# A change to a kernel

A Trainium2 kernel in Tile. Each change is traced through the code before it is run; then its result is given, and at the end why.

## The inputs

From the reference program:

~~~python
D_MODEL = 1024
BATCH = 1
SEQ = 2048
DEPTH = 2
DEC_BATCH = 1
DEC_SEQ = 512
PAST_LEN = 128
HEAD_DIM = 64
N_HEADS = D_MODEL // HEAD_DIM
N_KV_HEADS = N_HEADS // 4
GROUP = N_HEADS // N_KV_HEADS
ATTN_WIDTH = N_HEADS * HEAD_DIM
KV_WIDTH = N_KV_HEADS * HEAD_DIM
ATTN_IN_WIDTH = 2 * ATTN_WIDTH + 2 * KV_WIDTH
WINDOW = 128
BLOCK = 128
NUM_BUCKETS = 32
MAX_DISTANCE = 128
N_FGROUPS = 4
FGROUP_CH = D_MODEL // N_FGROUPS
FOURIER_WIDTH = D_MODEL
RMS_EPS = 1e-6
N_MIXERS = 2
N_ATTN_LAYERS = (DEPTH + 1) // 2
N_FOURIER_LAYERS = DEPTH // 2
kernel_name = "hybrid_window_gqa_fnet_encoder"
_drawn_inputs = setup_inputs
def setup_inputs(seed: int = 0) -> dict:
    key = jax.random.key(seed)
    ks = jax.random.split(key, 12)
    f32 = jnp.float32
    return {
        "x_prompt": jax.random.normal(ks[0], (BATCH, SEQ, D_MODEL), f32),
        "x_sample": jax.random.normal(ks[1], (DEC_BATCH, DEC_SEQ, D_MODEL), f32),
        "rel_bias": 0.5 * jax.random.normal(ks[2], (NUM_BUCKETS, N_HEADS), f32),
        "attn_norm": 1.0 + 0.02 * jax.random.normal(ks[3], (N_ATTN_LAYERS, D_MODEL), f32),
        "attn_w_in": jax.random.normal(ks[4], (N_ATTN_LAYERS, D_MODEL, ATTN_IN_WIDTH), f32) * D_MODEL ** -0.5,
        "attn_w_out": jax.random.normal(ks[5], (N_ATTN_LAYERS, ATTN_WIDTH, D_MODEL), f32) * ATTN_WIDTH ** -0.5,
        "attn_sink": 0.5 * jax.random.normal(ks[6], (N_ATTN_LAYERS, N_HEADS), f32),
        "fourier_norm": 1.0 + 0.02 * jax.random.normal(ks[7], (N_FOURIER_LAYERS, D_MODEL), f32),
        "fourier_w_gate": jax.random.normal(ks[8], (N_FOURIER_LAYERS, D_MODEL, FOURIER_WIDTH), f32) * D_MODEL ** -0.5,
        "fourier_w_out": jax.random.normal(ks[9], (N_FOURIER_LAYERS, FOURIER_WIDTH, D_MODEL), f32) * FOURIER_WIDTH ** -0.5,
        "final_norm": 1.0 + 0.02 * jax.random.normal(ks[10], (D_MODEL,), f32),
    }
def setup_inputs(seed=0):
    import zlib
    import numpy as np
    out = dict(_drawn_inputs(seed))
    spreads = {}
    factors = {'attn_norm': 8.0, 'attn_sink': 8.0, 'fourier_norm': 36.032, 'final_norm': 8.532}
    for name, (base, spread) in spreads.items():
        noise = np.random.default_rng([zlib.crc32(name.encode()), seed]).standard_normal(out[name].shape)
        drawn = base * np.exp(spread * noise) if base else spread * noise
        out[name] = __import__('jax').numpy.asarray(drawn.astype(out[name].dtype))
    for name, factor in factors.items():
        out[name] = (out[name] * factor).astype(out[name].dtype)
    return out
~~~

## The kernel

This version passes the check below. Parts that the changes do not touch are left out, as marked.

~~~python
import math
from collections import namedtuple
from contextlib import ExitStack
import concourse.bass as bass
from concourse import mybir
from concourse.masks import make_identity
from concourse._compat import with_exitstack
F32 = mybir.dt.float32
F32R = mybir.dt.float32r
BF16 = mybir.dt.bfloat16
I32 = mybir.dt.int32
AF = mybir.ActivationFunctionType
# ... lines 13 to 18 stand in the diff
SEQ = 2048
DEC = 512
T = SEQ + DEC
KD = D // P
# ... lines 23 to 27 left out
LINE = 512
LATE = (8, 9)
AGAIN = (0, 10, 11, 12)
CH = 512
CHUNKS = [(2048, SEQ, T), (0, 0, SEQ), (512, 0, SEQ), (1024, 0, SEQ), (1536, 0, SEQ)]
# ... lines 33 to 37 left out
):
    nc = tc.nc
    PE, ACT, DVE, POOL, SP = nc.tensor, nc.scalar, nc.vector, nc.gpsimd, nc.sync
    cpool = ctx.enter_context(tc.tile_pool(name="cpool", bufs=1))
    main = ctx.enter_context(tc.tile_pool(name="main", bufs=1))
    xp = ctx.enter_context(tc.tile_pool(name="xp", bufs=1))
    wstack = ctx.enter_context(ExitStack())
# ... lines 45 to 51 stand in the diff
    POOL.memset(mhalf, -0.5)
    g0s = cpool.tile([P, KD], F32, name="g0s")
    x1d = dram.tile([T, D], F32, name="x1d")
    s2d = [dram.tile([n, D], F32, name=f"s2d{i}") for i, n in enumerate((SEQ, DEC))]
# ... lines 56 to 64 left out
    def bank(name):
        if turning:
            return two_banks(name)[:, 0]
        return banks[-1].tile([P, 512], F32, tag="bank", name=name)
    turning = []
    def two_banks(name):
        return turning[0].tile([P, 2, 512], F32, tag="two", name=name)
# ... lines 72 to 87 left out
        return main.tile(shape, dtype, align_bytes=LINE, tag="hT", bufs=8, name=name)
    def inv_rms(ss, n, name, place=lambda ins: None):
        inv = main.tile([P, 8], F32, tag="inv", bufs=2, name=name)
# ... lines 91 to 93 left out
    def matmul3(out, a, b, start, stop, more=False, behind=None):
        for i, j in ((0, 0), (0, 1), (1, 0)):
            ins = pe(PE.matmul(out, a[i], b[j], start=start and i + j == 0, stop=stop and i == 1, skip_group_check=more))
            after(ins, behind)
        return ins
    def fetch_w(n, name, late=None):
        w32 = stage[late is not None or n > 19 or n in (6, 7, 18, 19)](f"w32{name}")
        load = SP.dma_start(w32, w_in[n] if n < 20 else w_out[(n - 20) // 4, (n - 20) % 4])
        if late:
            after(load, late)
        last_fetch[0] = load
        return w32
    def load_w(c, n, name, lo_engine=None, late=None, w32=None):
# ... lines 107 to 126 left out
        if late or n not in LATE + AGAIN:
# ... lines 128 to 130 left out
    def after(ins, anchor):
        if anchor is not None:
            tc.add_manual_dep(ins.ins, anchor.ins.name, ISSUE, reason="issue order")
    def seq(engine, ins):
        after(ins, chain.get(engine))
        chain[engine] = ins
        return ins
    def pe(ins):
        return seq(PE, ins) if PE in chain else ins
# ... lines 140 to 146 stand in the diff
                tok, lo_t, hi_t = CHUNKS[c]
                nt = min(640, hi_t - tok) // P
                ss = main.tile([P, 8], F32, tag="ss", bufs=2, name=f"ss{c}")
                xs = []
                def one(i):
# ... lines 152 to 157 left out
                    while len(xs) < min(nt, i + (2 if c > 1 else 1)):
                        t = len(xs)
                        xs.append(xtile([P, D], F32, f"xs{c}_{t}"))
                        after(SP.dma_start(xs[t], x[tok + t * P : tok + (t + 1) * P, :]), last_exp[0] or last_x[0])
# ... lines 162 to 181 stand in the diff
                n = min(640, hi_t - tok)
                hs, halo = [], []
                for k in range(KD):
                    if invb is None:
# ... lines 186 to 204 left out
                    if n > CH:
# ... lines 206 to 210 left out
                        )
# ... lines 212 to 221 stand in the diff
                    turned = PE.transpose(gp, g0r, ident[:KD, :KD])
                    after(turned, warm)
                elif i > WARM // 2:
# ... lines 225 to 251 left out
            def bias_rows():
# ... lines 253 to 259 left out
                ohr = ap.tile([33, 512], F32R, tag="tmp", bufs=2, name="ohr")
# ... lines 261 to 267 stand in the diff
                DVE.tensor_copy(brow, bp[:NH])
                POOL.dma_start(rowd, brow)
                sk = ap.tile([P, NH], F32, tag="sk", name="sk")
# ... lines 271 to 279 stand in the diff
            kall = ap.tile([P, 4, 2, 768], F32R, align_bytes=LINE, name="kwin")
            kwin = [kall[:, g] for g in range(4)]
            vblk = {}
            last_exp, last_evac, last_mul, last_lo = [None], [None], [None], [None]
            def scaled(ps, invb, name):
                if invb is not None:
                    DVE.tensor_tensor(ps, ps, invb[:, :CH], ALU.mult)
                return ps
            def kv_proj(c, hs, halo, norms=None, early=None):
# ... lines 289 to 305 left out
                wk = early or [load_w(c, 8 + t, f"k{c}_{t}", DVE) for t in range(2)]
                def wslice(w, k, c0, n):
                    hi, lo = w[k // 4]
                    ks = slice((k % 4) * 256 + c0, (k % 4) * 256 + c0 + n)
# ... lines 310 to 321 stand in the diff
                    ACT.copy(kh, ps)
                wv = []
                if norms is not None:
                    wv.append(load_w(c, 10, f"v{c}_0", DVE))
                    steps = norms()
# ... lines 327 to 331 left out
                else:
                    for t in range(2):
                        evac_k(t, kps[t], n, own0 + P)
                wv += [load_w(c, 10 + t, f"v{c}_{t}", DVE) for t in range(len(wv), 2)]
                blocks = [(hs, own0 + i * P, (tok + own0) // P + i) for i in range(n // P)]
                if halo:
# ... lines 338 to 351 stand in the diff
                        sc = 0.5
                        if inv is not None:
# ... lines 354 to 356 left out
                        DVE.scalar_tensor_tensor(v[:, :, 1, :], vp, sc, f32(v[:, :, 0, :]), ALU.mult, ALU.subtract)
                        vblk[b] = v
                if norms is not None:
# ... lines 360 to 411 stand in the diff
                st = {}
                def start(behind=None):
                    bt = ap.tile([P, 2, 386], F32, tag="bias", bufs=2, name=f"b{c}_{p}")
                    load = SP.dma_start(
# ... lines 416 to 423 left out
                def sinks():
# ... lines 425 to 429 left out
                    elif not c:
                        after(ends, last_inv[0])
                def span(b):
                    gb = tok // P + b
# ... lines 434 to 459 stand in the diff
                        scale=1.0, scalar=3.0e38, op0=ALU.add, op1=ALU.min, accum_out=s[:, 386:387],
                    ))
                def exps(b, j):
                    e0, e1 = edges(b)
                    s = st[b, j]
                    last_exp[0] = seq(ACT, ACT.activation(
                        s[:, e0:e1], s[:, e0:e1], AF.Exp, bias=s[:, 386:387], scale=-1.0, accum_out=s[:, 387:388]
                    ))
                def divide(b, j, act):
# ... lines 469 to 476 left out
                    else:
                        seq(DVE, DVE.tensor_scalar(s[:, ks], s[:, ks], den, None, ALU.mult, ALU.add, accum_out=s[:, 386:387]))
                def transp(b, second):
                    gb, k0, k1 = span(b)
# ... lines 481 to 490 stand in the diff
                                rows = slice(64 * h, 64 * h + 64)
                                pe(PE.transpose(
                                    ps[h][:, kb, j, :], ss[j][rows, 1 + kb * P : 1 + (kb + 1) * P], ident[rows, rows]
# ... lines 494 to 533 stand in the diff
                        up = seq(ACT, ACT.copy(hi, o))
                        low = eng.tensor_tensor(lo, o, f32(hi), ALU.subtract)
                        if eng is DVE:
# ... lines 537 to 540 left out
                def width(b):
                    gb, k0, k1 = span(b)
                    return k1 - k0
# ... lines 544 to 563 stand in the diff
                    if place is None:
                        place = main.tile([P, 512], F32, tag="xr", bufs=3, name=f"xr{c}_{half}_{i}")
                    load = load_q.dma_start(place, x[tok + i * P : tok + (i + 1) * P, half * 512 : half * 512 + 512])
# ... lines 567 to 571 left out
                    t = ap.tile([P, 6, 512], F32, align_bytes=LINE, tag="pt", bufs=1, name=f"xrl{c}")
# ... lines 573 to 575 left out
                def evac(half):
                    if inner and half == 0:
                        places()
                    for i in range(4):
                        if inner:
# ... lines 581 to 597 stand in the diff
                    cs = slice(i * 256, i * 256 + 256)
                    after(POOL.tensor_tensor(out[:, cs], a[:, cs], b[:, cs], op), last_lo[0])
            def gate_sums(k):
                rows = []
                def load():
                    for r in (2 * k, 2 * k + 1):
                        t = xtile([P, 2, 512], F32, f"w32g{r}")
                        src = w_gate[:, r // 2, :, (r % 2) * 512 : (r % 2) * 512 + 512]
                        after(SP.dma_start(t, src.rearrange("h p c -> p h c")), last_exp[0])
                        rows.append(t)
# ... lines 608 to 625 left out
                def load():
                    for r in (k, k + 4):
                        t = xtile([P, 2, 512], F32, f"w32e{r}")
                        src = w_fout[:, r // 2, :, (r % 2) * 512 : (r % 2) * 512 + 512]
                        after(SP.dma_start(t, src.rearrange("h p c -> p h c")), last_exp[0])
                        rows.append(t)
# ... lines 632 to 639 left out
                def split(dst, row, half):
                    src = rows[row][:, half]
                    t = xtile([P, 2, 512], F32R, f"e{k}_{row}{half}")
                    seq(ACT, ACT.copy(t[:, 0], src))
                    pieces(t[:, 1], src, f32(t[:, 0]), ALU.subtract)
                    stores.append((f32(dst), f32(t)))
# ... lines 646 to 697 left out
            for c in range(len(CHUNKS)):
# ... lines 699 to 704 left out
                if c:
                    invb0 = kv_proj(c, hs, halo)
                else:
                    invb0 = kv_proj(c, hs, halo, first_norms, early)
                rowd, sk = bias
# ... lines 710 to 737 stand in the diff
                        if i == 24:
                            norm_steps = stats(c + 1)
# ... lines 740 to 746 stand in the diff
                        AHEAD[i]()
                    if c == 0 and i % 8 == 3 and 1 <= i // 8 < 3:
                        load_w(0, LATE[i // 8 - 1], f"late{i // 8}", late=last_exp[0])
                for n in range(17):
                    new = (at[n // 2], 2 * (n % 2)) if n < 16 else None
                    old = (at[(n - 1) // 2], 2 * ((n - 1) % 2)) if n else None
                    order = older = ()
                    if new:
                        order = sorted((new[1], new[1] + 1), key=new[0].width)
# ... lines 756 to 824 stand in the diff
                        op[i]()
                        op[i] = lambda: None
                tail = op
            return tail
# ... lines 829 to 835 stand in the diff
                return fp.tile(shape, dtype, align_bytes=LINE, tag="L", bufs=20, name=name)
            def right(shape, dtype, name):
                return zp.tile(shape, dtype, align_bytes=LINE, tag="R", bufs=16, name=name)
# ... lines 839 to 841 left out
            def split(t, src, lo_engine=DVE, place=lambda key, ins: ins):
                place("act", ACT.copy(t[:, 0], src))
                for cs in (slice(0, 256), slice(256, 512)) if lo_engine is POOL else (slice(0, 512),):
                    place("dve", lo_engine.tensor_tensor(t[:, 1, cs], src[:, cs], f32(t[:, 0, cs]), ALU.subtract))
                return t[:, 0], t[:, 1]
# ... lines 847 to 883 left out
                def __init__(self, n, ts):
                    self.n, self.ts, self.x, self.ps, self.A, self.F, self.S = n, ts, [None, None], {}, {}, {}, {}
                    self.zs = [None, None]
                def load(self, i, queue=SP):
                    t = self.ts[i]
                    self.x[i] = xtile([P, D], F32, f"x1_{t}")
                    queue.dma_start(self.x[i], x1d[t * P : (t + 1) * P, :])
# ... lines 891 to 926 left out
                def parts(self, i):
                    self.S[i] = split(left([P, 2, 512], F32R, f"S{i}_{self.n}"), self.F[i])
# ... lines 929 to 989 left out
            def gates(pr, hooks):
# ... lines 991 to 993 left out
                X = psum2.tile([P, 512], F32, tag="acc", name=f"X{n}")
# ... lines 995 to 998 left out
                    th = main.tile([P, 512], F32, tag="xr", bufs=3, name=f"gt{pr.ts[i]}_{half}")
# ... lines 1000 to 1084 left out
            for i, s in enumerate(tail):
# ... lines 1086 to 1090 left out
                if i in (8, 10):
                    pairs[1].norms((8, 10).index(i) ^ 1)
                if 1 <= i < 9:
                    w, k = split_steps[i - 1]
# ... lines 1095 to 1100 stand in the diff
            def turns1(pr):
# ... lines 1102 to 1161 left out
            gfb = fp.tile([P, D], F32, tag="gb", bufs=1, name="gfb")
# ... lines 1163 to 1242 left out
                def scaled():
                    ins = placed("dve", DVE.scalar_tensor_tensor(x2, x2, inv[:, 0:1], gfb, ALU.mult, ALU.mult))
                    after(ins, last_b[0])
                    after(SP.dma_start(out_rows(r), x2), last_read[0])
# ... lines 1247 to 1274 left out
            class Outs:
                def __init__(self, k1, us):
                    self.n, self.us, self.ps, self.A, self.F, self.S, self.x2 = k1, us, {}, {}, {}, {}, None
                def load(self):
                    self.x2 = [residual(r) for u, r in self.us]
# ... lines 1280 to 1320 left out
                def rest(self):
                    self.halve(3)
                    self.own(1, 1)
                def products(self, hooks, last=False):
# ... lines 1325 to 1347 left out
                    X = psum2.tile([P, 512], F32, tag="acc", name=f"Xo{self.n}")
# ... lines 1349 to 1362 left out
                    else:
                        ya, yb = zt("ya"), zt("yb")
                        weighed = DVE.tensor_tensor(ya, xa, gfb, ALU.mult)
# ... lines 1366 to 1398 left out
                    inv = main.tile([P, 8], F32, tag="inv", bufs=2, name="invl")
# ... lines 1400 to 1443 left out
                def get():
                    s2s.extend(gated(name, r, place) for r, place in zip(tiles, s2_places))
# ... lines 1446 to 1508 left out
            A, S = ALU.add, ALU.subtract
# ... lines 1510 to 1521 left out
            turning.append(es.enter_context(tc.tile_pool(name="psum4", bufs=2, space=PSUM, reuse_waits="tile")))
# ... lines 1523 to 1560 left out
                t = main.tile([P, 512], F32, tag="xr", bufs=3, name=name)
# ... lines 1562 to 1635 left out
    half, exact = 16, 8
# ... lines 1637 to 1646 left out
    def parts(a):
        m, e = np.frexp(a)
        hi = np.ldexp(np.round(m * 4096.0) / 4096.0, e)
        return hi.astype(np.float32), (a - hi).astype(np.float32)
# ... lines 1651 to 1657 left out
    for k1 in range(9):
        th = 2.0 * np.pi * ((n2 * (k1 + 16 * k2)) % SEQ) / SEQ
        cs, sn = parts(np.cos(th)), parts(np.sin(th))
# ... lines 1661 to 1706 left out
~~~

## The check

Each version is built for the chip and then run in the instruction-level simulator with its race detector on. The run must end, and the outputs must be finite and agree with the reference within bounds. A version can fail by a data race, a semaphore race, a deadlock, NaN or inf, wrong values, a read of memory that it has not written, or a refusal by the build. The simulator fills memory that was never written with NaN and refuses most reads of bytes that still belong to an earlier tile. Tile gives a tile its slot at its first write; tiles of one tag take their slots in the order in which the code first writes them, while other ready work may be reordered; a deadlock over slots is found when the kernel is built. The race detector takes semaphore waits and drains, with what follows from them, as order. Queue order serves between TensorE's matmuls and transposes, except in the row-tile case below; on another engine it does not order a compute instruction's write after an earlier compute instruction's read, whatever the distance. It also counts as data races, when nothing orders them, two engines on one PSUM bank and 32-partition quadrant, reads included; two matmuls from different row tiles of one tiling mode into one bank and quadrant; and two Pool instructions in which different Q7 cores both read or both write the same 16 partitions, the cores being counted from each operand's start partition. A wait on an engine's compute instruction covers its earlier compute instructions. Most reads of SBUF or PSUM bytes last written under another tensor's name are refused, padding included.

## Change 1, to the kernel above

~~~diff
--- before.py
+++ after.py
@@ -13,6 +13,7 @@
 ALU = mybir.AluOpType
 PSUM = bass.MemoryType.PSUM
 ISSUE = mybir.DependencyInfo(mybir.DependencyClass.NoSync, mybir.DependencyReason.DATA)
+DONE = mybir.DependencyInfo(mybir.DependencyClass.Sync, mybir.DependencyReason.DATA)
 DRAM = bass.MemoryType.DRAM
 P = 128
 D = 1024
@@ -45,7 +46,9 @@
     wp = wstack.enter_context(tc.tile_pool(name="wp", bufs=1, side="right"))
     dram = ctx.enter_context(tc.tile_pool(name="dram", bufs=1, space=DRAM))
     pstack = ctx.enter_context(ExitStack())
-    banks = [pstack.enter_context(tc.tile_pool(name="psum", bufs=4, space=PSUM))]
+    banks = []
+    pj = pstack.enter_context(tc.tile_pool(name="psum", bufs=1, space=PSUM)).tile([P, 4, 512], F32, name="pj")
+    spt = pstack.enter_context(tc.tile_pool(name="spsum", bufs=1, space=PSUM)).tile([P, 4, 512], F32, name="spt")
     ident = cpool.tile([P, P], F32, name="ident")
     make_identity(nc, ident)
     mhalf = cpool.tile([P, 8], F32, name="mhalf")
@@ -140,7 +143,6 @@
     def attention_phase():
         with ExitStack() as es:
             ap = es.enter_context(tc.tile_pool(name="attn", bufs=1))
-            spsum = es.enter_context(tc.tile_pool(name="spsum", bufs=1, space=PSUM))
             stage.append(lambda name: wp.tile([P, D], F32, align_bytes=LINE, tag="uT", bufs=8, name=name))
             stage.append(lambda name: xtile([P, D], F32, name))
             def stats(c):
@@ -162,20 +164,29 @@
                 return [lambda i=i: one(i) for i in range(nt + 1)] + [
                     lambda: inv_rms(ss, nt, f"inv{c}", lambda ins: seq(DVE, ins) if c > 1 else None)
                 ]
-            def spread(c, inv, place=None):
+            def spread_halves(c, inv):
                 tok, lo_t, hi_t = CHUNKS[c]
                 nt = min(640, hi_t - tok) // P
-                if c:
-                    invb = ap.tile([P, 640], F32, tag="invb", name=f"invb{c}")
-                else:
-                    invb = main.tile([P, 512], F32, tag="xr", bufs=3, name=f"invb{c}")
-                step = 3 if place is None else 4
-                for i0 in range(0, nt, step):
-                    m = min(step, nt - i0)
-                    ps = spt[3 - i0 // 3][:, 2:386] if place is None else place
-                    for i in range(m):
-                        PE.transpose(ps[:, i * P : (i + 1) * P], inv[:, i0 + i : i0 + i + 1].to_broadcast([P, P]), ident)
-                    last_inv[0] = ACT.copy(invb[:, i0 * P : (i0 + m) * P], ps[:, : m * P])
+                invb = ap.tile([P, 640], F32, tag="invb", name=f"invb{c}")
+                for i in range(nt):
+                    for h in range(2):
+                        rows = slice(64 * h, 64 * h + 64)
+                        pe(PE.transpose(
+                            spt[:, 2 + h, i * 64 : i * 64 + 64], inv[rows, i : i + 1].to_broadcast([64, P]), ident[rows, rows]
+                        ))
+                by_half = invb.rearrange("p (i h q) -> p h i q", h=2, q=64)
+                for h in range(2):
+                    last_inv[0] = ACT.copy(
+                        by_half[:, h, :nt], spt[:, 2 + h, : nt * 64].rearrange("p (i q) -> p i q", q=64)
+                    )
+                return invb
+            def spread(c, inv, place):
+                tok, lo_t, hi_t = CHUNKS[c]
+                nt = min(640, hi_t - tok) // P
+                invb = main.tile([P, 512], F32, tag="xr", bufs=3, name=f"invb{c}")
+                for i in range(nt):
+                    PE.transpose(place[:, i * P : (i + 1) * P], inv[:, i : i + 1].to_broadcast([P, P]), ident)
+                last_inv[0] = ACT.copy(invb[:, : nt * P], place[:, : nt * P])
                 return invb
             def make_h(c, invb, between={}):
                 tok, lo_t, hi_t = CHUNKS[c]
@@ -212,10 +223,10 @@
                         halo.append((hl[:, k % 4, 0], hl[:, k % 4, 1]))
                 return hs, halo
             idle = nc.const_aps.tensor(1.0, [P, 512], BF16)
-            ps = bank("idle")
+            ps = pj[:, 3]
             g0r = ap.tile([KD, P], F32, tag="tmp", bufs=2, name="g0r")
             ACT.dma_start(g0r, g0.rearrange("(k p) -> k p", p=P))
-            gp = bank("g0t")[:, :KD]
+            gp = pj[:, 2, :KD]
             for i in range(WARM):
                 warm = PE.matmul(ps, idle[:, :P], idle, start=True, stop=True)
                 if i == WARM // 2:
@@ -261,7 +272,7 @@
                 POOL.tensor_copy(ohr, oh)
                 after(ACT.copy(rbs[:, 0], rb), last_h[0])
                 after(DVE.tensor_tensor(rbs[:, 1], rb, f32(rbs[:, 0]), ALU.subtract), last_h[1])
-                bp = bank("bp")
+                bp = pj[:, 0]
                 for part in range(2):
                     PE.matmul(bp[:NH], rbs[:, part], ohr, start=not part, stop=part == 1)
                 brow = ap.tile([NH, 512], F32, tag="tmp", bufs=2, name="brow")
@@ -271,9 +282,6 @@
                 after(SP.dma_start(sk, bass.AP(sink.tensor, sink.offset, [[0, P], [1, NH]])), last_x[0])
                 DVE.tensor_scalar(sk, sk, -1.0, None, ALU.mult)
                 return rowd, sk
-            spt = []
-            for i in range(4):
-                spt.append(spsum.tile([P, 512], F32, name=f"spt{i}"))
             def zeros(s):
                 for cs in (slice(0, 2), slice(386, 388)):
                     DVE.memset(s[:, cs], 0.0)
@@ -310,12 +318,12 @@
                     return hi[:, ks], lo[:, ks]
                 def cols(h, c0, n):
                     return h[0][:, c0 : c0 + n], h[1][:, c0 : c0 + n]
-                kps = [spt[1 + t][:, :n] for t in range(2)]
+                kps = [(pj if c else spt)[:, 1 + t, :n] for t in range(2)]
                 for k in range(KD):
                     for t in range(2):
                         matmul3(kps[t], wslice(wk, k, t * P, P), cols(hs[k], own0, n), k == 0, k == KD - 1)
                 if halo:
-                    ps = spt[3][:, :256]
+                    ps = pj[:, 3, :256]
                     for k in range(KD):
                         matmul3(ps, halo[k], wslice(wk, k, 0, 256), k == 0, k == KD - 1)
                     kh = ap.tile([P, 256], F32, tag="tmp", bufs=2, name=f"kh{c}")
@@ -338,14 +346,15 @@
                     blocks.append((halo, 0, tok // P + 4))
                 for i0 in range(0, len(blocks), 4):
                     group = blocks[i0 : i0 + 4]
-                    ps = [bank(f"vp{c}_{i0}_{i}")[:, :256] for i in range(1 if norms else 0, len(group))]
                     if norms:
-                        ps.insert(0, spt[3][:, :256])
+                        ps = [spt[:, 3, :256]] + [pj[:, i, :256] for i in range(1, 4)]
+                    else:
+                        ps = [spt[:, i, :256] for i in range(4)] if not i0 else [pj[:, 2, :256]]
                     for k in range(KD):
                         for i, (src, c0, b) in enumerate(group):
                             matmul3(ps[i], cols(src[k], c0, P), wslice(wv, k, 0, 256), k == 0, k == KD - 1)
                         if norms is not None and k == 4:
-                            invb = spread(c, inv, spt[0])
+                            invb = spread(c, inv, spt[:, 0])
                     for i, (src, c0, b) in enumerate(group):
                         v = ap.tile([P, 4, 2, HD], F32R, align_bytes=LINE, tag="v", bufs=6, name=f"v{c}_{b}")
                         vp = ps[i].rearrange("p (g d) -> p g d", g=4)
@@ -360,52 +369,73 @@
                     for t in range(2):
                         evac_k(t, kps[t], n, own0 + P)
                 if halo:
-                    pt = spt[0][:, :256]
+                    pt = pj[:, 3, :256]
                     for t in range(2):
                         PE.transpose(pt[:, t * P : t * P + P], kh[:, t * P : t * P + P], ident)
                         evac_k(t, pt[:, t * P : t * P + P], P, CH + P)
-                for t in range(4):
-                    zeros(spt[t])
+                for t in range(2):
+                    zeros(spt[:, t])
                 return invb
-            def qg_proj(c, p, hs, res, invb=None):
-                steps = []
+            class Product:
+                def __init__(self, place, left, right):
+                    self.ps, self.left, self.right, self.done, self.last = place, left, right, 0, [None, None]
+                def parts(self, k, rows):
+                    a, b = self.left(k), self.right(k)
+                    return [t[rows] for t in a], [t[rows] for t in b]
+                def flags(self):
+                    self.done += 1
+                    return {"start": self.done == 1, "stop": self.done == 6 * KD, "skip_group_check": True}
+                def whole(self, k):
+                    first = self.done == 0
+                    self.done += 6
+                    matmul3(self.ps, self.left(k), self.right(k), first, self.done == 6 * KD, True)
+            def beside(*pairs):
+                swapped([(unit[0].last, h) for pair in pairs for h, unit in enumerate(pair) if unit is not None])
+                for upper, lower in pairs:
+                    both = []
+                    for h, unit in enumerate((upper, lower)):
+                        if unit is not None:
+                            both.append((unit[0], h) + unit[0].parts(unit[1], slice(64 * h, 64 * h + 64)))
+                    for i, j in ((0, 0), (0, 1), (1, 0)):
+                        for out, h, a, b in both:
+                            out.last[h] = pe(PE.matmul(out.ps, a[i], b[j], **out.flags()))
+            def swapped(places):
+                before = []
+                for last, h in places:
+                    if last[1 - h] is not None:
+                        before.append(last[1 - h])
+                        last[1 - h] = None
+                if before:
+                    wait = pe(PE.nop())
+                    for ins in before:
+                        tc.add_manual_dep(wait.ins, ins.ins.name, DONE, reason="other rows of a bank")
+            def qg_proj(c, i, hs, res, invb=None):
+                p, which = i // 2, "qg"[i % 2]
+                n = 12 + p if i % 2 else p
                 st = {}
                 def fetch():
-                    for which, n in (("q", p), ("g", 12 + p)):
-                        st["w32" + which] = fetch_w(n, f"{which}{c}_{p}")
+                    st["w32"] = fetch_w(n, f"{which}{c}_{p}")
                 def load():
-                    for which, n in (("q", p), ("g", 12 + p)):
-                        st[which] = load_w(c, n, f"{which}{c}_{p}", None if p else DVE, w32=st.get("w32" + which))
-                def mm(which, k):
-                    if k == 0:
-                        st["ps" + which] = bank(f"{which}p{c}_{p}")
+                    st["w"] = load_w(c, n, f"{which}{c}_{p}", None if p else DVE, w32=st.get("w32"))
+                def left(k):
                     ks = slice(k * P, (k + 1) * P)
-                    w = st[which]
-                    matmul3(st["ps" + which], (w[0][:, ks], w[1][:, ks]), hs[k], k == 0, k == KD - 1)
+                    return [t[:, ks] for t in st["w"]]
+                out = Product(pj[:, i % 4], left, lambda k: hs[k])
                 def evac_q():
-                    ps = scaled(st["psq"], invb, f"q{p}")
+                    ps = scaled(out.ps, invb, f"q{p}")
                     qab = ap.tile([P, 2, CH], F32R, align_bytes=LINE, tag="qab", bufs=2, name=f"qab{c}_{p}")
                     seq(ACT, ACT.activation(qab[:, 0], ps, AF.Copy, scale=-0.125))
                     lo = DVE.scalar_tensor_tensor(qab[:, 1], ps, -0.125, f32(qab[:, 0]), ALU.mult, ALU.subtract)
                     seq(DVE, lo)
                     res["q"] = qab
                 def evac_g():
-                    ps = scaled(st["psg"], invb, f"g{p}")
+                    ps = scaled(out.ps, invb, f"g{p}")
                     th = ap.tile([P, CH], F32, tag="tmp", bufs=2, name=f"th{c}_{p}")
                     seq(ACT, ACT.activation(th, ps, AF.Tanh, scale=0.5))
                     s = ap.tile([P, CH], F32, tag="s", bufs=2, name=f"s{c}_{p}")
                     seq(DVE, DVE.scalar_tensor_tensor(s, th, 1.0, ps, ALU.add, ALU.mult))
                     res["s"] = s
-                def one(which, evac, k):
-                    mm(which, k)
-                    if k == KD - 1:
-                        if c == p == 0 and which == "g":
-                            late.append(evac)
-                        else:
-                            evac()
-                for which, evac in (("q", evac_q), ("g", evac_g)):
-                    steps += [lambda which=which, evac=evac, k=k: one(which, evac, k) for k in range(KD)]
-                return fetch, load, steps
+                return fetch, load, out, evac_g if i % 2 else evac_q
             def attention(c, p, res, uTs):
                 tok, lo_t, hi_t = CHUNKS[c]
                 g = p // 2
@@ -434,26 +464,24 @@
                     k0 = 1 if tok + b * P == lo_t else 0
                     k1 = 2 if tok + (b + 1) * P == hi_t else 3
                     return gb, k0, k1
-                def scores(b, banks):
+                def scores(b):
                     gb, k0, k1 = span(b)
                     for i, (qp, kp) in enumerate(((0, 0), (0, 1), (1, 0))):
                         for j in range(2):
                             rows = slice(64 * j, 64 * j + 64)
                             pe(PE.matmul(
-                                banks[j][:, 2 + k0 * P : 2 + k1 * P],
+                                spt[:, j, 2 + k0 * P : 2 + k1 * P],
                                 res["q"][rows, qp, b * P : (b + 1) * P],
                                 kwin[g][rows, kp, b * P + k0 * P : b * P + k1 * P],
                                 start=i == 0,
                                 stop=i == 2,
                             ))
-                    for j in range(2):
-                        st["ps", b, j] = banks[j]
                 def edges(b):
                     gb, k0, k1 = span(b)
                     return (1 + k0 * P, 386) if k1 == 3 else (0, 1 + k1 * P)
                 def biased(b, j):
                     e0, e1 = edges(b)
-                    ps = st.pop(("ps", b, j))
+                    ps = spt[:, j]
                     s = st[b, j] = ap.tile([P, 388], F32, tag="S", bufs=5, name=f"S{c}_{p}_{b}_{j}")
                     seq(DVE, DVE.tensor_tensor_reduce(
                         out=s[:, e0:e1], in0=ps[:, 1 + e0 : 1 + e1], in1=st["bias"][:, j, 386 - e1 : 386 - e0][:, ::-1],
@@ -481,10 +509,7 @@
                     ss = [st.pop((b, j)) for j in range(2)]
                     if not second:
                         st["pts"] = ap.tile([P, 2, 2, 3, 2, P], F32R, align_bytes=LINE, tag="pt", bufs=1, name=f"pts{c}_{p}_{b}")
-                    ps = [bank(f"pt{c}_{p}_{b}_{h}")[:, :384] for h in range(2 - second)]
-                    if second:
-                        ps.append(spt[0][:, 2:386])
-                    ps = st["pt", b] = [t.rearrange("p (k j q) -> p k j q", k=3, j=2) for t in ps]
+                    ps = [spt[:, 2 + h, :384].rearrange("p (k j q) -> p k j q", k=3, j=2) for h in range(2)]
                     for j in range(2):
                         for kb in range(k0, k1):
                             for h in range(2):
@@ -494,40 +519,56 @@
                                 ))
                 def parts(b):
                     gb, k0, k1 = span(b)
-                    for h, ps in enumerate(st.pop(("pt", b))):
+                    for h in range(2):
+                        ps = spt[:, 2 + h, :384].rearrange("p (k j q) -> p k j q", k=3, j=2)
                         hi, lo = (st["pts"][:, i, b % 2, k0:k1, :, 64 * h : 64 * h + 64] for i in range(2))
                         seq(ACT, ACT.copy(hi, ps[:, k0:k1]))
                         seq(DVE, DVE.tensor_tensor(lo, ps[:, k0:k1], f32(hi), ALU.subtract))
-                def av(b):
-                    gb, k0, k1 = span(b)[0], span(b)[1], span(b + 1)[2]
+                def av(b, places):
                     pts = st.pop("pts")
-                    out = st["av"] = bank(f"av{c}_{p}_{b}")
-                    by_b = out.rearrange("p (b c) -> p b c", b=2)
-                    todo = [(gb, slice(1, 4, 2), by_b), (gb + 1, slice(2, 5, 2), by_b)]
-                    if k0 == 0:
-                        todo.append((gb - 1, 0, out[:, :256]))
-                    if k1 == 3:
-                        todo.append((gb + 2, 5, out[:, 256:]))
-                    for n, (kb, at, to) in enumerate(todo):
-                        v = vblk[kb][:, g].rearrange("p a d -> p (a d)")
-                        for part in range(2):
-                            pt = pts[:, part].rearrange("p b k h q -> p (b k) (h q)")[:, at]
-                            pe(PE.matmul(
-                                to, v, pt, start=n == part == 0, stop=part == 1 and n in (1, len(todo) - 1),
-                                skip_group_check=n > 1,
-                            ))
+                    st["av"] = places
+                    products, last = [], [[None, None], [None, None]]
+                    for i in range(2):
+                        gb, k0, k1 = span(b + i)
+                        for kb in range(k0, k1):
+                            v = vblk[gb - 1 + kb][:, g].rearrange("p a d -> p (a d)")
+                            for part in range(2):
+                                pt = pts[:, part, i, kb].rearrange("p h q -> p (h q)")
+                                products.append((i, v, pt))
+                    by_block = [[m for m in products if m[0] == i] for i in range(2)]
+                    def half(swap):
+                        todo = by_block[::-1] if swap else by_block
+                        if swap:
+                            swapped([(last[1], 0), (last[0], 1)])
+                        for n in range(max(map(len, todo))):
+                            for h in range(2):
+                                if n < len(todo[h]):
+                                    i, v, pt = todo[h][n]
+                                    rows = slice(64 * h, 64 * h + 64)
+                                    last[i][h] = pe(PE.matmul(
+                                        places[i][:, :256], v[rows], pt[rows], start=not swap and n == 0,
+                                        stop=swap and n == len(todo[h]) - 1, skip_group_check=True,
+                                    ))
+                    return lambda: half(False), lambda: half(True)
                 def out_evac(b):
-                    ps = st.pop("av").rearrange("p (b h q) -> p b h q", b=2, h=2)
+                    places = st.pop("av")
                     t2 = ap.tile([64, 2, 2, P], F32, tag="t2", bufs=1, name=f"t2{c}_{p}_{b}")
-                    last_evac[0] = seq(ACT, ACT.copy(t2, ps[64:128]))
+                    if isinstance(places, list):
+                        groups = [(slice(i, i + 1), t[:, None, :256]) for i, t in enumerate(places)]
+                    else:
+                        groups = [(slice(0, 2), places.whole[:, :, :256])]
+                    groups = [(at, t.rearrange("p b (h q) -> p b h q", h=2)) for at, t in groups]
+                    for at, ps in groups:
+                        last_evac[0] = seq(ACT, ACT.copy(t2[:, at], ps[64:128]))
                     cs = slice(b * P, (b + 2) * P)
                     uT = st["uT"]
                     if p == 7 and b == 2:
-                        o, eng = ps[:, :, 0], DVE
+                        o, eng = groups[0][1][:, :, 0], DVE
                     else:
                         o, eng = ap.tile([P, 2, P], F32, tag="o", bufs=2, name=f"o{c}_{p}_{b}"), POOL
-                    for j in range(2):
-                        seq(DVE, DVE.tensor_tensor(o[64 * j : 64 * j + 64], ps[0:64, :, j], t2[:, :, j], ALU.add))
+                    for at, ps in groups:
+                        for j in range(2):
+                            seq(DVE, DVE.tensor_tensor(o[64 * j : 64 * j + 64, at], ps[0:64, :, j], t2[:, at, j], ALU.add))
                     s, hi, lo = (t.rearrange("p (b q) -> p b q", b=2) for t in (res["s"][:, cs], uT[:, 0, cs], uT[:, 1, cs]))
                     eng.tensor_tensor(o, o, s, ALU.mult)
                     def split():
@@ -544,20 +585,21 @@
                 return start, sinks, width, scores, biased, exps, divide, transp, parts, av, out_evac
             def out_proj(c, uTs):
                 tok = CHUNKS[c][0]
-                steps = []
                 st = {}
-                def mm(half, k, tiles):
-                    if k == 0 and 3 in tiles:
-                        own = [bank(f"op{c}_{half}_{i}") for i in range(3 if half else 1)]
-                        st["ps"] = own + spt[:1] if half else spt[1:] + own
-                    if k % 2 == 0 and 3 in tiles:
-                        st["w", k // 2] = load_w(c, 20 + half * 4 + k // 2, f"o{c}_{half}_{k}")
-                    hi, lo = st["w", k // 2]
-                    ws = slice((k % 2) * 512, (k % 2) * 512 + 512)
+                def load(half, m):
+                    st[half, m] = load_w(c, 20 + half * 4 + m, f"o{c}_{half}_{2 * m}")
+                def product(half, i):
+                    def left(k):
+                        return [t[:, i * P : (i + 1) * P] for t in uTs[k]]
+                    def right(k):
+                        return [t[:, (k % 2) * 512 : (k % 2) * 512 + 512] for t in st[half, k // 2]]
+                    return Product(spt[:, i] if half else pj[:, (3, 2, 1, 0)[i]], left, right)
+                outs = [[product(half, i) for i in range(4)] for half in range(2)]
+                def mm(half, k, tiles=range(4)):
+                    if half and k % 2 == 0:
+                        load(half, k // 2)
                     for i in tiles:
-                        cs = slice(i * P, (i + 1) * P)
-                        a = (uTs[k][0][:, cs], uTs[k][1][:, cs])
-                        matmul3(st["ps"][i], a, (hi[:, ws], lo[:, ws]), k == 0, k == KD - 1)
+                        outs[half][i].whole(k)
                 inner = c < len(CHUNKS) - 1
                 load_q, store_q = SP if inner else POOL, POOL
                 def residual(half, i, place=None):
@@ -581,17 +623,25 @@
                             xt = ahead[half, i]
                         else:
                             xt = residual(half, i, res_tile.pop(0) if res_tile and i == 3 else None)
-                        DVE.tensor_tensor(xt, xt, st["ps"][i], ALU.add)
+                        DVE.tensor_tensor(xt, xt, outs[half][i].ps, ALU.add)
                         store = store_q.dma_start(x1d[tok + i * P : tok + (i + 1) * P, half * 512 : half * 512 + 512], xt)
                         if inner and half:
                             after(store, last_mul[0])
-                steps += [lambda k=k: mm(0, k, (3,)) for k in range(6)]
-                steps += [lambda k=k: mm(0, k, range(3)) for k in range(6)]
-                steps += [lambda k=k: mm(0, k, range(4)) for k in range(6, KD)]
-                steps.append(lambda: evac(0))
-                steps += [lambda k=k: mm(1, k, range(4)) for k in range(KD)]
+                def rest():
+                    for k in (3, 4, 5, 6):
+                        outs[0][0].whole(k)
+                    for i in (1, 2):
+                        outs[0][i].whole(6)
+                    mm(0, 7)
+                steps = [rest, lambda: evac(0)]
+                steps += [lambda k=k: mm(1, k) for k in range(KD)]
                 steps.append(lambda: evac(1))
-                return steps
+                return load, outs[0], steps
+            class Both:
+                def __init__(self, whole):
+                    self.whole = whole
+                def __getitem__(self, i):
+                    return self.whole[:, i]
             Heads = namedtuple("Heads", "start sinks width scores biased exps divide transp parts av out_evac")
             def pieces(out, a, b, op):
                 for i in range(2):
@@ -710,28 +760,38 @@
                 uTs = []
                 res = [{} for p in range(8)]
                 at = [Heads(*attention(c, p, res[p], uTs)) for p in range(8)]
-                fetches, loads, work = [], [], []
-                for p in range(8):
-                    fetch, load, steps = qg_proj(c, p, hs, res[p], invb0)
-                    fetches.append(fetch)
-                    loads.append(load)
-                    work += steps
+                fetches, loads, o, evacs = zip(*(qg_proj(c, i, hs, res[i // 2], invb0) for i in range(16)))
+                load_op, op_tiles, op = out_proj(c, uTs)
+                loads += tuple(lambda m=m: load_op(0, m) for m in range(4))
                 loads[0]()
+                loads[1]()
                 at[0].start()
                 at[0].sinks()
-                ahead_n = 16 if c == 0 else 12
                 chain.pop(PE, None)
-                for s in work[:8]:
-                    s()
-                loads[1]()
-                for s in work[8:ahead_n]:
-                    s()
-                m = 15 * KD - ahead_n
-                quota = [m * (i + 1) // 27 - m * i // 27 for i in range(27)] + [4, 4]
-                assert sum(quota) == len(work) - ahead_n
-                work = work[ahead_n:]
-                op = out_proj(c, uTs)
-                split = None
+                for k in range(KD):
+                    o[0].whole(k)
+                evacs[0]()
+                loads[2]()
+                loads[3]()
+                loads[4]()
+                for k in range(4):
+                    o[1].whole(k)
+                four = range(4)
+                def fills(n):
+                    t0, t1, t2, t3 = op_tiles
+                    if n < 14:
+                        x, y, z = (o + (t3,))[n + 1 : n + 4]
+                        return [((y, k), (x, 4 + k)) for k in four], [((y, 4 + k), (z, k)) for k in four]
+                    if n == 14:
+                        return [((t3, k), (o[15], 4 + k)) for k in four], [
+                            ((t3, 4), (t2, 0)), ((t3, 5), (t2, 1)), ((t2, 0), (t3, 4)), ((t2, 1), (t3, 5)),
+                        ]
+                    if n == 15:
+                        return [((t2, 2 + k), (t1, k)) for k in four], [((t1, k), (t2, 2 + k)) for k in four]
+                    return [((t1, 4), (t0, 0)), ((t1, 5), (t0, 1))], [
+                        ((t0, 0), (t1, 4)), ((t0, 1), (t1, 5)), ((t0, 2), (t3, 6)), ((t3, 6), (t0, 2)),
+                    ]
+                out_evac = None
                 def extra(i):
                     nonlocal norm_steps, invb, inv
                     if c + 1 < len(CHUNKS):
@@ -740,7 +800,7 @@
                         if i >= (38 if c else 24) and i % (2 if c else 4) == 0 and norm_steps:
                             inv = norm_steps.pop(0)()
                         elif i == 56:
-                            invb = spread(c + 1, inv)
+                            invb = spread_halves(c + 1, inv)
                     if c in EXTRA and i in EXTRA[c]:
                         EXTRA[c][i]()
                     if c == len(CHUNKS) - 1 and i in AHEAD:
@@ -756,69 +816,73 @@
                     if old:
                         older = sorted((old[1], old[1] + 1), key=lambda b: 0 if c else old[0].width(b))
                     behind = None
-                    if c == 0 and n in (8, 10):
-                        fetches[n // 2 + 2]()
+                    if c == 0 and n in (6, 8):
+                        for i in (n + 6, n + 7):
+                            fetches[i]()
                         behind = last_fetch[0]
                     if n % 2 == 0 and n < 14:
                         at[n // 2 + 1].start(behind)
-                    if n % 2 and n // 2 + 2 < 8:
-                        loads[n // 2 + 2]()
                     chain.setdefault(PE, None)
+                    first, second = fills(n)
+                    if n == 0:
+                        beside(*(((o[1], 4 + k), (o[2], k)) for k in four))
+                    if old:
+                        old[0].transp(older[0], 0)
                     if new:
                         one, two = order
                         on_act = new[1] if c else one
-                        new[0].scores(one, spt[:2])
-                        if c:
-                            new[0].scores(two, spt[2:])
+                        new[0].scores(one)
+                    split = out_evac() if out_evac else None
+                    if old:
+                        old[0].parts(older[0])
+                    if new:
                         for j in range(2):
                             new[0].biased(one, j)
-                    if old:
-                        old[0].transp(older[0], 0)
-                    if new and not c:
-                        new[0].scores(two, spt[2:])
+                        for j in range(2):
+                            new[0].exps(one, j)
+                    if split:
+                        split()
+                    beside(*first)
+                    if new:
+                        new[0].divide(one, 0, False)
+                        new[0].divide(one, 1, on_act == one)
+                    if n < 15:
+                        evacs[n + 1]()
+                        loads[n + 5]()
                     if old:
                         old[0].transp(older[1], 1)
-                    ahead_j = 2 if n == 15 else 1 if c and old else 0
                     if new:
-                        for j in range(ahead_j):
-                            new[0].biased(two, j)
+                        new[0].scores(two)
                     if old:
-                        for b in older:
-                            old[0].parts(b)
+                        old[0].parts(older[1])
                     if new:
                         for j in range(2):
-                            new[0].exps(one, j)
-                    if split and c:
-                        split()
-                        split = None
-                    if new:
-                        for j in range(ahead_j, 2):
                             new[0].biased(two, j)
-                        while late:
-                            late.pop()()
-                        new[0].divide(one, 0, False)
                         for j in range(2):
                             new[0].exps(two, j)
-                        new[0].divide(one, 1, on_act == one)
                         for j in range(2):
                             new[0].divide(two, j, j and on_act == two)
-                    for i in range(quota[2 * n] if n < 15 else 18 - n):
-                        (work or op).pop(0)()
-                    if split:
-                        split()
-                        split = None
+                    cut = 2 if n == 14 else 3
+                    beside(*second[:cut])
                     if old:
-                        old[0].av(old[1])
-                        split = old[0].out_evac(old[1])
+                        if n > 14:
+                            places = Both(spt[:, 0:2])
+                        elif n % 4 == 3:
+                            places = [pj[:, 3], pj[:, 0]]
+                        else:
+                            places = Both(pj[:, n % 4 : n % 4 + 2])
+                        halves = old[0].av(old[1], places)
+                        halves[0]()
+                    beside(*second[cut : cut + 1])
+                    if old:
+                        halves[1]()
+                        out_evac = lambda old=old: old[0].out_evac(old[1])
+                    beside(*second[cut + 1 :])
                     if n % 2 and n < 15:
                         at[n // 2 + 1].sinks()
                     for i in range(4 * n, 4 * n + 4):
                         extra(i)
-                    if n == 16:
-                        split()
-                    half = quota[2 * n + 1] if n < 14 else 4 if n == 14 else 2
-                    for i in range(half):
-                        (work or op).pop(0)()
+                out_evac()()
                 chain.pop(PE)
                 if c == len(CHUNKS) - 1:
                     for i in range(2):
@@ -829,7 +893,6 @@
     def fourier_phase(tail):
         with ExitStack() as es:
             fp = es.enter_context(tc.tile_pool(name="four", bufs=1, reuse_waits="tile"))
-            psum2 = es.enter_context(tc.tile_pool(name="psum2", bufs=3, space=PSUM, side="right", reuse_waits="tile"))
             gb = fp.tile([P, D], F32, tag="gb", bufs=1, name="g1b")
             mir = fp.tile([P, 8], I32, name="mir")
             def left(shape, dtype, name):
@@ -1095,6 +1158,7 @@
                     take(ready[w, k], k, left, *{"T": ("T2", "T1"), "B": ("B11", "B22")}[w])
             wstack.close()
             pstack.close()
+            psum2 = es.enter_context(tc.tile_pool(name="psum2", bufs=3, space=PSUM, side="right", reuse_waits="tile"))
             p3 = es.enter_context(ExitStack())
             banks.append(p3.enter_context(tc.tile_pool(name="psum3", bufs=5, space=PSUM, reuse_waits="tile")))
             zp = es.enter_context(tc.tile_pool(name="zp", bufs=1, side="right", reuse_waits="tile"))
~~~

### Trace

1. Hunks in order.
- `DONE`: a Sync dependency.
- `banks = []`; `pj` and `spt` become two [P, 4, 512] fp32 PSUM tiles, 4 banks each.
- `spsum` leaves the attention phase.
- `spread_halves` is new (64-row transposes into `spt[:, 2 + h]`); `spread` keeps `place` only.
- Warm-up, `gp`, `bp` move to `pj[:, 3]`, `pj[:, 2]`, `pj[:, 0]`; the `spt` list goes.
- `kv_proj`: `kps`, halo and V move among `pj`/`spt`; `zeros` covers `spt` 0 and 1 only.
- `Product`, `beside`, `swapped`: projections as 64-row matmuls, a `PE.nop` carrying waits; `qg_proj` uses `pj[:, i % 4]`.
- `scores`/`biased` use `spt` 0, 1; `transp`/`parts` use `spt` 2, 3.
- `av` becomes row-tiled; `out_evac` is deferred.
- `out_proj` uses `pj[:, (3, 2, 1, 0)[i]]` and `spt[:, i]`; `Both`, `fills` and the new loop.
- `psum2` opens after `pstack.close()`.

2. Does PSUM fit? Attention: 4 + 4 = 8 banks of 2 KiB. After `pstack.close()`: `psum2` 3 + `psum3` 5 = 8. A `bank()` or `psum2` use before that close would break the build; the `tail` loop's lines are left out, and no printed line there makes such a call.

3. Does each product get its 48 counts? A unit `(o, k)` in `beside` counts 3. `o[1]`: `whole(0..3)` 24, lower 4..7 at n == 0 (12), lower 4..7 in `fills(0)` first (12). That is lower 4..7 twice, so the position in the pair needs a second look. The n == 0 call is `((o[1], 4 + k), (o[2], k))`: `o[1]` is upper. Corrected: upper 4..7, then lower 4..7, 48 complete before `evacs[1]`. `o[2]`: lower 0..3 (n == 0 call), upper 0..3 (first, y), upper 4..7 (second, y), lower 4..7 (n = 1 first, x). The pattern holds up to `o[15]` at n = 14. `t3`: z at n = 13 lower 0..3, n = 14 upper 0..3, both halves of 4, 5, n = 16 both halves of 6, `mm(0, 7)`; `rest` adds `whole(6)` for i in (1, 2) and 3..6 for i = 0. `t0` has 0..2, `t1` and `t2` have 0..5 in both halves. All k are covered once.

4. Do `av` places overwrite a live product? `o[i]` sits in bank i % 4. At n, second half, `o[n+2]` and `o[n+3]` are live; `o[n+1]` was evacuated by `evacs[n + 1]`, `o[n]` earlier. Places are banks n % 4 and (n + 1) % 4: n = 1 banks 1, 2; n = 3 banks 3, 0. `out_evac()` runs at n + 1 before `beside(*first)`, and `o[n+4]` first writes bank n % 4 in the second half of n + 1. n = 13: z = `t3` in bank 0? `o[15]` is in bank 3 and `t3` = `op_tiles[3]` is `pj[:, 0]`; places are banks 1, 2. n = 14: places 2, 3, live `t3` (0), `t2` (1). n = 15: `t1` starts bank 2 after `out_evac`; places are `spt` 0, 1, after the last `biased`. n = 16: `t0` starts bank 3. No clash.

5. Are the inputs ready? `uTs[k]` is completed by the `split` of old pair 2k + 1, run at n = 2k + 3 before `beside(*first)`. n = 13 uses k ≤ 3, n = 14 second k ≤ 5 (done at 13), n = 16 k = 6 (done at 15). `loads[n + 5]`: index 16 (m = 0) at n = 11, m = 2 at n = 13, m = 3 at n = 14, each ahead of use. Slot depth for weights lies in `load_w`, whose lines are left out.

6. Are the pad columns zero? `biased` reads columns 0..386 at most. `zeros` covers `spt` 0, 1 at columns 0:2 and 386:388, at the end of `kv_proj`; `scores` writes only 2..386. `spread_halves` at i == 56 (n = 14) uses banks 2, 3, between `parts` and the next `transp`; 5 × 64 = 320 columns fit. Places in `spt` 0, 1 start at n = 15, when scores are over for that chunk.

7. Row-tile swap inside a product. `swapped` collects `last[1 - h]` and makes `wait = pe(PE.nop())` depend on it with `DONE`; the next matmuls follow by `ISSUE`. The check takes semaphore waits with what follows as order. The Trainium skill, "PSUM — Partial Sum Buffer", warns that a nop's increment is no completion signal; here the nop waits and the matmul carries the increment. Whether Tile emits a wait between two PE instructions for a manual Sync edge is not printed; `swapped` is the line meant to close it.

8. Is a bank handed between owners across row tiles without that wait? `last` is per product, so hand-overs rest on evacuation. `o[n+1]` ends lower; the evac reads wait on it; `av` then writes upper rows into bank (n + 1) % 4? In `half(False)` block 0 uses h = 0 in `places[0]`, block 1 uses h = 1 in `places[1]`; both first writes wait on the evac reads (write after read across engines), which order them after the earlier matmuls. `o[n+4]` likewise waits on `out_evac`. `halves[1]` swaps with `swapped([(last[1], 0), (last[0], 1)])`: waits on `last[1][1]` and `last[0][0]`, the right pair.

9. Calls with both halves of one product? n = 14: `cut = 2` gives [(t3,4),(t2,0)], [(t3,5),(t2,1)], then `second[2:3]`, `second[3:]`: consistent halves per call. n = 16: `cut = 3` makes `beside(*second[:3])` = ((t0,0),(t1,4)), ((t0,1),(t1,5)), ((t0,2),(t3,6)): t0 upper, t1 and t3 lower, consistent. Then ((t3,6),(t0,2)) swaps both, in its own call with its own `swapped`. Between them only `halves[0]`. n = 15 second: `t1` upper, `t2` lower throughout. Every call keeps one half per bank.

10. Accumulation bits in `av`. Each bank gets `start` once, from `half(False)`, n == 0; all 128 partitions and columns 0..256 are written, so later matmuls add. `scores` j uses bank j with rows j throughout; `transp` and `spread_halves` h use bank 2 + h with rows h. At n = 15, `places[0]` = `spt` 0 takes lower rows only after the swap wait. `rest` follows with full-row `whole`, a different tiling mode.

11. Engine pairs on a bank. `out_evac`: ACT reads `ps[64:128]`, DVE reads `ps[0:64]` after `t2`; for p == 7, b == 2, DVE writes `o` in place in `spt` 0, 1, 4-byte, one PSUM input per instruction except `tensor_tensor(o, ps[0:64], t2)` where the second is an output. `groups[0]` is the `Both` form at n = 16, so `o[..., at]` spans both blocks. Same-bank pairs of two engines within one tensor are serialised by Tile's bank tracking, which now covers whole `pj` and `spt`.

12. Deadlock: tag "S" has 5 slots. Old holds 4; `transp(older[0])` frees 2 before `biased(one)` takes 2, `transp(older[1])` frees 2 before `biased(two)`. Peak 4. Tag "qab" with 2 slots: `evacs[n + 1]` at odd n writes q of head (n + 1) / 2, one ahead. Tag "s": `evacs[n+1]` at n = 2p writes s_p; s_(p-2) was last read by `out_evac` at n = 2p - 1. Two slots suffice.

13. Weighing. Counts, banks and slots close on printed lines. The riskiest new access is the opposite-row matmul into a product's bank, closed by `tc.add_manual_dep(wait.ins, ins.ins.name, DONE, ...)`; if it yielded no wait, a race would come first. Second are slot cycles and build refusals in lines left out. The forecast is a pass.

Verdict before the run: it passes the check (chance of passing: 62 in 100).

### Result

The version passed the check. It also gave the right result on a Trainium2 chip.

## Why change 1 passed

A near version failed with a data race:

~~~text
PsumBankConflict: PSUM bank conflict (core 0): PE WRITE(pj_72) and the earlier PE WRITE(pj_72) both use PSUM bank 2, partitions 0-31, and nothing orders them: the earlier instruction is PE instruction #231 and engine PE is only synchronized with PE instructions through #195. PSUM collision: two Tensor Engine matmuls from different row tiles (stationary operands at SBUF partitions 64 and 0, tiling mode 64x128) write the same PSUM bank quadrant (partitions 0-127 and 0-127) without ordering. The PE array runs different row tiles of one tiling mode concurrently; on trn2 this is NRT error 1004 (PSUM_COLLISION) at 4 or more fp32 columns per matmul and silently wrong sums at 1-2 columns.
[cut]
~~~

From that version to this one:

~~~diff
--- before.py
+++ after.py
@@ -14,4 +14,5 @@
 PSUM = bass.MemoryType.PSUM
 ISSUE = mybir.DependencyInfo(mybir.DependencyClass.NoSync, mybir.DependencyReason.DATA)
+DONE = mybir.DependencyInfo(mybir.DependencyClass.Sync, mybir.DependencyReason.DATA)
 DRAM = bass.MemoryType.DRAM
 P = 128
@@ -378,5 +379,5 @@
             class Product:
                 def __init__(self, place, left, right):
-                    self.ps, self.left, self.right, self.done = place, left, right, 0
+                    self.ps, self.left, self.right, self.done, self.last = place, left, right, 0, [None, None]
                 def parts(self, k, rows):
                     a, b = self.left(k), self.right(k)
@@ -390,12 +391,23 @@
                     matmul3(self.ps, self.left(k), self.right(k), first, self.done == 6 * KD, True)
             def beside(*pairs):
+                swapped([(unit[0].last, h) for pair in pairs for h, unit in enumerate(pair) if unit is not None])
                 for upper, lower in pairs:
                     both = []
                     for h, unit in enumerate((upper, lower)):
                         if unit is not None:
-                            both.append((unit[0],) + unit[0].parts(unit[1], slice(64 * h, 64 * h + 64)))
+                            both.append((unit[0], h) + unit[0].parts(unit[1], slice(64 * h, 64 * h + 64)))
                     for i, j in ((0, 0), (0, 1), (1, 0)):
-                        for out, a, b in both:
-                            pe(PE.matmul(out.ps, a[i], b[j], **out.flags()))
+                        for out, h, a, b in both:
+                            out.last[h] = pe(PE.matmul(out.ps, a[i], b[j], **out.flags()))
+            def swapped(places):
+                before = []
+                for last, h in places:
+                    if last[1 - h] is not None:
+                        before.append(last[1 - h])
+                        last[1 - h] = None
+                if before:
+                    wait = pe(PE.nop())
+                    for ins in before:
+                        tc.add_manual_dep(wait.ins, ins.ins.name, DONE, reason="other rows of a bank")
             def qg_proj(c, i, hs, res, invb=None):
                 p, which = i // 2, "qg"[i % 2]
@@ -516,5 +528,5 @@
                     pts = st.pop("pts")
                     st["av"] = places
-                    products = []
+                    products, last = [], [[None, None], [None, None]]
                     for i in range(2):
                         gb, k0, k1 = span(b + i)
@@ -527,4 +539,6 @@
                     def half(swap):
                         todo = by_block[::-1] if swap else by_block
+                        if swap:
+                            swapped([(last[1], 0), (last[0], 1)])
                         for n in range(max(map(len, todo))):
                             for h in range(2):
@@ -532,5 +546,5 @@
                                     i, v, pt = todo[h][n]
                                     rows = slice(64 * h, 64 * h + 64)
-                                    pe(PE.matmul(
+                                    last[i][h] = pe(PE.matmul(
                                         places[i][:, :256], v[rows], pt[rows], start=not swap and n == 0,
                                         stop=swap and n == len(todo[h]) - 1, skip_group_check=True,
~~~

The most fragile point is the split of one product into two 64-row tiles that accumulate in one PSUM bank. In `beside`, a unit is written with `slice(64 * h, 64 * h + 64)`, and `fills` later gives the same product the other half. The Trainium skill, "PSUM — Partial Sum Buffer", states that different row tiles may not access one bank at the same time and that software must order them; the check's text and the message say the same.

The near version had only queue order there. Its message names two PE writes to `pj_72`, bank 2, from stationary partitions 64 and 0. The pair is likely `o[2]` in `pj[:, i % 4]`: lower rows in the `n == 0` call `((o[1], 4 + k), (o[2], k))`, then upper rows as `y` in `fills(0)`, the first swap in program order.

This version records `out.last[h] = pe(PE.matmul(...))`, and `swapped` issues `wait = pe(PE.nop())` with `tc.add_manual_dep(wait.ins, ins.ins.name, DONE, ...)` on the other half's last matmul; later matmuls are chained behind the nop by `pe`. The increment sits on the matmul and the nop only waits. `av` gets the same guard through `swapped([(last[1], 0), (last[0], 1)])`; removing that call alone is not run. The chip run also gave the right result.

The trace in hindsight. Steps 7 and 9 decided it: `swapped` with `DONE`, one half per bank in each call. Step 3 first puts `o[1]` in the lower rows of the n == 0 call and then corrects this itself; its counts of 48 stand. Steps 2 and 5 rested on left-out lines, step 7 on unprinted builder behaviour. The two runs settle that the manual Sync edge yields a wait; the pass settles the build and slot doubts.

To carry over. When a change splits a 128-row contraction into 64-row matmuls that accumulate in one PSUM bank, check every point where the bank changes row half for a semaphore wait that covers the other half's last matmul, directly or through what follows from it, or an explicit drain; PE queue order does not serve there.
